# A change to a kernel

A Trainium2 kernel in raw Bass. Each change is traced through the code before it is run; then its result is given, and at the end why.

## The inputs

From the reference program:

~~~python
D_MODEL = 1024
BATCH = 1
SEQ = 512
DEPTH = 1
CHUNK = 64
N_LEFT_CHUNKS = 8
BAND = (N_LEFT_CHUNKS + 1) * CHUNK
A_HEADS = 8
A_HEAD_DIM = 64
A_WIDTH = A_HEADS * A_HEAD_DIM
REL_CLIP = 256
B_HEADS = 8
B_HEAD_DIM = 64
B_WIDTH = B_HEADS * B_HEAD_DIM
IDX_HEADS = 8
IDX_DIM = 32
TOPK_MAX = 256
Q_BLOCK = 128
ROPE_THETA = 500000.0
ROT_DIM_B = B_HEAD_DIM // 4
ROT_DIM_IDX = IDX_DIM // 4
EPS = 1e-6
NEG = -1e30
SPLIT_SIZES = (
    A_WIDTH, A_WIDTH, A_WIDTH, A_WIDTH,
    B_WIDTH, B_HEAD_DIM, B_HEAD_DIM, B_WIDTH,
    IDX_HEADS * IDX_DIM, IDX_DIM, IDX_HEADS,
    D_MODEL, D_MODEL,
)
IN_WIDTH = sum(SPLIT_SIZES)
DEPTH_2 = 2
N_MIXERS = 2
N_A_LAYERS = (DEPTH_2 + 1) // 2
N_B_LAYERS = DEPTH_2 // 2
HG_HEADS = 6
HG_KDIM = 128
HG_VDIM = 128
HG_CHUNK = 64
HG_F = HG_HEADS * HG_KDIM
HG_V = HG_HEADS * HG_VDIM
MLA_HEADS = 6
MLA_Q_LORA = 384
MLA_KV_LORA = 256
MLA_NOPE = 128
MLA_ROPE = 64
MLA_QK = MLA_NOPE + MLA_ROPE
MLA_VDIM = 128
ROPE_THETA_2 = 10000.0
MIX_W = 768
def setup_inputs(seed=0):
    out = dict(first_inputs(seed))
    for name, value in second_inputs(seed + 1).items():
        if name != "x":
            out[name + "_2"] = value
    return out
def setup_inputs(seed=0):
    import zlib
    import numpy as np
    out = dict(_drawn_inputs(seed))
    spreads = {}
    factors = {'norm_gain': 3.452,
     'b_merge': 8.0,
     'rel_bias': 5.569,
     'mix_norm_g_2': 3.402,
     'ffn_norm_g_2': 2.84,
     'mem_norm_g_2': 8.0,
     'mem_q_norm_g_2': 8.0,
     'mem_k_norm_g_2': 8.0,
     'conv_b_2': 2.913,
     'hg_lb_logits_2': 2.902,
     'hg_out_norm_g_2': 4.622,
     'mla_qa_norm_g_2': 8.0,
     'mla_kva_norm_g_2': 8.0,
     'mla_q_norm_g_2': 8.0,
     'mla_k_norm_g_2': 8.0}
    for name, (base, spread) in spreads.items():
        noise = np.random.default_rng([zlib.crc32(name.encode()), seed]).standard_normal(out[name].shape)
        drawn = base * np.exp(spread * noise) if base else spread * noise
        out[name] = __import__('jax').numpy.asarray(drawn.astype(out[name].dtype))
    for name, factor in factors.items():
        out[name] = (out[name] * factor).astype(out[name].dtype)
    return out
~~~

## The kernel

This version passes the check below. Parts that the changes do not touch are left out, as marked.

~~~python
import itertools
from contextlib import ExitStack
import numpy as np
import concourse.bass as bass
from concourse import mybir
F32 = mybir.dt.float32
F32R = mybir.dt.float32r
I32 = mybir.dt.int32
I8 = mybir.dt.int8
ALU = mybir.AluOpType
ACT = mybir.ActivationFunctionType
P = 128
TOK = 512
NT = TOK // P
D = 1024
KD = D // P
# ... lines 17 to 22 left out
DH = 64
# ... lines 24 to 26 left out
MEM = 256
HG = 6
LEVELS = [64, 32, 16, 8, 4, 2, 1]
MLH = 6
FF = 22
RING = 4
# ... lines 33 to 45 left out
        self.slabs, self.banks, self.kts, self.empties = slabs, banks, kts, empties
        self.done = slabs[-1] + 1
    def bank(self, t=0):
        return PLACE[self.banks[t]]
def plan_stream():
    jobs, emptied, place, before, n, u, at_ = {}, [], [], [], 0, 0, 0
# ... lines 52 to 57 left out
        for _ in range(nbank):
# ... lines 59 to 128 left out
JOBS, EMPTIED, PLACE, BEFORE, NSLAB = plan_stream()
# ... lines 130 to 136 left out
    for group, names, parts, m, nt in (("mk", [f"mk{l}{k}" for l in range(2) for k in range(2)], 1, 2, MEM // P),
                                       ("qm0", ["qm00", "qm01"], 1, 2, NT), ("hoa", ["ho0", "ho1", "ho2"], 1, 1, NT),
                                       ("hob", ["ho3", "ho4"], 1, 1, NT), ("hoc", ["ho5"], 1, 1, NT),
                                       ("cq", ["cq"], 3, 1, NT), ("ckv", ["ckv"], 2, 1, NT),
                                       ("qm1", ["qm10", "qm11"], 1, 2, NT), ("qn", [f"qn{h}" for h in range(MLH)], 2, 1, NT),
                                       ("kn", [f"kn{h}" for h in range(MLH)], 1, 1, NT)):
# ... lines 143 to 161 left out
def build(nc, stream, xt_in, memt_in, pars, convp, consts, rope_tabs, toep, masks8, resets, cz_in, pos_in, out):
    with ExitStack() as ctx:
# ... lines 164 to 176 left out
        WL = at("WL", [P, SPLIT, SLAB], 72, F32R)
        CONST = at("CONST", [P, 7, P], 80)
        IDENT, ONES, BONES, ROTB, ROTI, ROTM, CHB = (CONST[:, i, :] for i in range(7))
# ... lines 180 to 183 left out
        SB = at("SB", [P, 2, TOK], 90)
        PB = at("PB", [P, 3, TOK], 94)
        PT = at("PT", [P, 2, TOK], 100)
        SQ = at("SQ", [P, 2, TOK], 104)
        RS = at("RS", [P, TOK], 108)
        TMP = at("TMP", [P, 2, TOK], 110)
# ... lines 190 to 230 left out
        HK, HQ = HKQ[:, 0:HG, :], HKQ[:, HG:2 * HG, :]
        HV = at("HV", [P, NT, HG * P], A0 + 44)
# ... lines 233 to 237 left out
        QX = at("QX", [P, TOK], A0 + 76)
# ... lines 239 to 241 left out
        GH = at("GH", [P, FF, TOK], A0 + 0, F32R)
# ... lines 243 to 262 left out
        YLM = at("YLM", [P, 2, TOK], A0 + 68, F32R)
# ... lines 264 to 269 left out
        SC = [bank(f"SC{i}") for i in range(2)]
        TB = bank("TB")
        OB = bank("OB")
        DB = [DBS[:, i, :] for i in range(4)] + [TB[:, :]]
        RB = [TB, OB]
        RH = [RS, SB[:, 1, :]]
        LOGIT = (SC[0], SC[1], TB, OB)
        RELU = (SB[:, 0, :], SB[:, 1, :], PB[:, 0, :], PB[:, 1, :])
        SUMS_AT = {"mk": (SC[0], 0), "qm0": (SC[0], 16), "hoa": (TB, 16), "hob": (TB, 32), "hoc": (TB, 40),
# ... lines 279 to 293 left out
        raw_in = [sem(f"raw_in{i}") for i in range(RING)]
        hi_done = sem("hi_done")
        lo_done = sem("lo_done")
        slab_used = sem("slab_used")
# ... lines 298 to 312 left out
        hs_rb = sem("hs_rb")
# ... lines 314 to 346 left out
        hs_done = sem("hs_done")
# ... lines 348 to 354 left out
        lv_cp = sem("lv_cp")
# ... lines 356 to 380 left out
        PROB = (PB[:, 0, :], PB[:, 1, :], PB[:, 2, :], RS[:, :])
# ... lines 382 to 434 left out
        segments, g = {}, 0
# ... lines 436 to 448 left out
        def _(sp):
# ... lines 450 to 457 left out
            with sp.Fori(1, NSLAB // RING) as it:
                for j in range(RING):
                    sp.wait_ge(lo_done, it * RING + (j - RING + 1))
# ... lines 461 to 467 left out
        def _(pool):
            def low(j, n):
                s = j % SPLIT
                pool.wait_ge(hi_done, n + 1)
                nc.gpsimd.tensor_tensor(WL[:, s, :], RAW[:, j, :], WH[:, s, :].bitcast(F32),
                                        ALU.subtract).then_inc(lo_done, 1)
            def lows(first, end):
                a, b = -(-first // RING), end // RING
                for n in range(first, a * RING):
                    low(n % RING, n)
                with pool.Fori(a, b) as it:
                    for j in range(RING):
                        low(j, it * RING + j)
                for n in range(b * RING, end):
                    low(n % RING, n)
            s0 = JOBS["hg0"].slabs[0]
            lows(0, JOBS["za7"].done + SPLIT)
            lows(JOBS["za7"].done + SPLIT, s0)
            pool.wait_ge(decays_ready, 1)
            pool.wait_ge(exp_done, segments["m0"][-1][1]["g"] + 1)
            for h in range(HG):
                b = HB[:, h, :]
                for l in range(8):
# ... lines 491 to 498 left out
                        ev = e.rearrange("p (n s m) -> p n s m", s=2, m=m)
                        ref = bv[:, :, 0, m - 1:m].broadcast_to([P, TOK // (2 * m), m])
                        nc.gpsimd.tensor_tensor(ev[:, :, 1, :], bv[:, :, 1, :], ref, ALU.subtract)
                        nc.gpsimd.tensor_tensor(ev[:, :, 0, :], ref, bv[:, :, 0, :], ALU.subtract).then_inc(lv_e, 1)
                    else:
# ... lines 504 to 513 stand in the diff
        def _(pe):
            mm = nc.tensor.matmul
            def wait_empty(u):
                if BEFORE[u] is not None:
                    who, c = EMPTIED[BEFORE[u]]
                    pe.wait_ge(act_emptied if who == "act" else dve_emptied, c)
            def feature_job(*args, **kw):
                for _ in feature_tiles(*args, **kw):
                    pass
            def feature_tiles(name, hi, lo, n=TOK, xready=None, inputs=None):
                job = JOBS[name]
                u = job.banks[0]
                wait_empty(u)
                o = DB[job.bank()][:, 0:n]
                for k in range(job.kts):
                    sl = job.slabs[k // 8]
                    s, c = sl % SPLIT, slice(P * (k % 8), P * (k % 8) + P)
                    if k % 8 == 0:
                        pe.wait_ge(lo_done, sl + 1)
                    if xready is not None:
                        pe.wait_ge(xl_done, xready + k + 1)
                    if inputs is not None:
                        pe.wait_ge(*inputs(k))
                    mm(o, WH[:, s, c], hi(k), start=(k == 0), stop=False)
                    mm(o, WH[:, s, c], lo(k), start=False, stop=False)
                    last = mm(o, WL[:, s, c], hi(k), start=False, stop=(k == job.kts - 1))
                    if k % 8 == 7 or k == job.kts - 1:
                        last.then_inc(slab_used, 1)
                    yield
            def packed_job(name, operands):
                for _ in packed_tiles(name, operands):
                    pass
            def packed_tiles(name, operands):
# ... lines 547 to 550 left out
                for a, (hi, lo) in enumerate(operands):
                    wait_empty(job.banks[a])
                    o = DB[job.bank(a)][:, :]
                    for k in range(job.kts):
# ... lines 555 to 558 left out
                        last = mm(o, WL[:, s, c], hi(k), start=False, stop=(k == job.kts - 1))
                    if a == len(operands) - 1:
                        last.then_inc(slab_used, 1)
# ... lines 562 to 565 left out
            def token_tiles(name, hi, lo, n, tiles=NT, xready=None):
                job = JOBS[name]
                per = job.kts // len(job.slabs)
                for j, sl in enumerate(job.slabs):
                    pe.wait_ge(lo_done, sl + 1)
                    s = sl % SPLIT
                    for kk in range(per):
                        k = j * per + kk
                        if xready is not None:
                            pe.wait_ge(xl_done, xready + k + 1)
                        for t in range(tiles):
                            if k == 0:
                                wait_empty(job.banks[t])
                            o = DB[job.bank(t)][:, 0:n]
                            c, ts = slice(n * kk, n * kk + n), slice(P * t, P * t + P)
                            mm(o, hi(k)[:, ts], WH[:, s, c], start=(k == 0), stop=False)
                            mm(o, lo(k)[:, ts], WH[:, s, c], start=False, stop=False)
                            last = mm(o, hi(k)[:, ts], WL[:, s, c], start=False, stop=(k == job.kts - 1))
                        if kk == per - 1:
                            last.then_inc(slab_used, 1)
                        yield
            def xh(k):
                return XH[:, k, :]
            def xl(k):
                return XL[:, k, :]
            def sum_cols(o, sq, mat, start=True, stop=True, step=None):
                m, nt = mat.shape[-1], sq.shape[-1] // P
                for t in range(nt):
                    c = t * (step or m)
                    last = mm(o[:, c:c + m], sq[:, P * t:P * t + P], mat, start=start and t == 0,
                              stop=stop and t == nt - 1)
                return last
            def spread(o, src):
                for t in range(src.shape[-1] // P):
                    last = mm(o[:, P * t:P * t + P], src[:, P * t:P * t + P], IDENT, start=True, stop=True)
                return last
            def norm_sum(q, n=TOK):
                pe.wait_ge(acc_done, ACC[q] + (KD - 1 if q in SQB else 1))
                if q == 3:
                    sum_cols(SC[0][:, 4:8], TMP[:, 1, 0:n], ONES[:, 0:1]).then_inc(ss_done, 1)
                else:
                    sum_cols(SC[0], PB[:, 0 if q in SQB else 2, 0:n], ONES[:, 0:1]).then_inc(ss_done, 1)
            def norm_spread(q, n=TOK):
                pe.wait_ge(rs_ready, q + 1)
                if q == 3:
# ... lines 611 to 617 stand in the diff
                for k in range(n + 3):
                    if k < n:
                        pair = seg[k]
                        if pair[0]["scored"] > 0:
                            pe.wait_ge(bm_done, pair[0]["scored"])
                        for a in range(len(pair[0]["qk"])):
                            for s in pair:
# ... lines 625 to 631 stand in the diff
                        pe.wait_ge(pt_done, pair[0]["g"] // 2 + 1)
                        if pair[0]["first"] and pair[1]["left"]:
                            pe.wait_ge(o_out, pair[1]["left"])
                        nv = len(pair[0]["v"])
                        _, pt = flipped(pair[0])
                        for t in range(nv):
                            for e, s in enumerate(pair):
                                last = mm(s["o"], s["v"][t], pt[:, e, P * t:P * t + P], start=(t == 0), stop=(t == nv - 1))
                        last.then_inc(pv_done, 1)
                    if 2 <= k < n + 2:
                        pair = seg[k - 2]
                        if pair[0]["g"]:
                            pe.wait_ge(pt_done, pair[0]["g"] // 2)
                        tb, _ = flipped(pair[0])
                        for e, s in enumerate(pair):
                            pe.wait_ge(nrm_done, s["g"] + 1)
                            for t in range(s["w"] // P):
                                last = nc.tensor.transpose(tb[:, e, P * t:P * t + P], PROB[s["g"] % 4][:, P * t:P * t + P], IDENT)
                        last.then_inc(tr_done, 1)
            def rotate(r, mat, src, ready):
# ... lines 652 to 654 left out
                mm(RB[r % 2 if r < 8 else 0][:, :], mat, src, start=True, stop=True).then_inc(rot_done, 1)
            def emptied(name, by=act_emptied):
                return by, EMPTIED[JOBS[name].banks[-1]][1]
            def head_sum(group, a, part=0):
                q0, names, m, nt = GROUPS[group]
                bank_, c0 = SUMS_AT[group]
                idxs = HEADS[names[a]][1]
                c = c0 + m * nt * a
                o, idx = bank_[:, c:c + m * nt], idxs[part]
                mat = BONES[:, 0:P:DH] if m == 2 else ONES[:, 0:1]
                sq = (TMP[:, int(names[a][2]) % 2, :] if group[:2] == "ho" else square_at(idx))[:, 0:P * nt]
                pe.wait_ge(hs_sq, idx + 1)
                if group == "qn":
                    o = bank_[:, c0 + 8 * (a // 2) + (a % 2) * (part == 0):c0 + 8 * (a // 2) + 8]
                    mat = BONES[:, 0:P:DH] if part else mat
                    sum_cols(o, sq, mat, part == 0 and a == 0, part == 1 and a == MLH - 2, 2).then_inc(hs_ss, 1)
                else:
                    sum_cols(o, sq, mat, part == 0, part == len(idxs) - 1).then_inc(hs_ss, 1)
# ... lines 673 to 683 stand in the diff
            norm_spread(0)
            feature_job("vbiw", xh, xl, xready=0)
            feature_job("iq0", xh, xl)
            pe.wait_ge(*emptied("vbiw"))
            for t in range(NT):
                last = nc.tensor.transpose(TB[:, 128 * t:128 * t + 72], SQ[0:72, 1, P * t:P * t + P], IDENT[0:72, 0:72])
            last.then_inc(vb_turned, 1)
            for k in ("iq1", "ik", "kb"):
                feature_job(k, xh, xl)
            pe.wait_ge(tabs_in, 16 * 6)
            pe.wait_ge(vb_turned, 2)
            rotate(0, ROTI, IQ[:, 0, :], emptied("iq0"))
            rotate(1, ROTI, IQ[:, 1, :], emptied("iq1"))
            feature_job("qa0", xh, xl)
            rotate(2, ROTI, IK[:, :], emptied("ik"))
            rotate(3, ROTB, KBT[:, :], emptied("kb"))
            feature_job("qa1", xh, xl)
# ... lines 701 to 703 left out
            for i in range(1, NT):
                for four in range(IDXH // 4):
                    if n:
                        pe.wait_ge(irelu_done, n)
                    for h in range(4):
                        r = slice(IDXD * h, IDXD * h + IDXD)
                        mm(LOGIT[h][:, 0:P * (i + 1)], IQ[r, four, P * i:P * i + P], IK[r, 0:P * (i + 1)],
                           start=True, stop=True).then_inc(ilog_done, 1)
                        n += 1
                    feature_job(fill[n // 4 - 1], xh, xl)
            token_job("va", xh, xl, 512)
            for g in ("qb", "ga", "gb"):
                for k in range(4):
                    feature_job(f"{g}{k}", xh, xl)
                    if g == "gb":
                        rotate(4 + k, ROTB, QB[:, k, :], emptied(f"qb{k}"))
# ... lines 720 to 726 stand in the diff
                if k == 0:
                    pe.wait_ge(o_out, 8)
                packed_job(f"pab{k}", [(lambda j: YAH[:, j, :], lambda j: YAL[:, j, :]),
                                       (lambda j: YBH[:, j, :], lambda j: YBL[:, j, :])])
            pe.drain().then_inc(arena_free, 1)
            for k in range(KD):
                feature_job(f"o1_{k}", lambda j: MH[:, j, :], lambda j: ML[:, j, :],
                            inputs=(lambda j: (zb_used, j + 1)) if k == 0 else None)
                if k == 0:
                    norm_sum(1, MEM)
                if k == 2:
                    norm_spread(1, MEM)
            def memory_halves(l):
                return lambda j: MXH[:, j, MEM * l:MEM * l + MEM], lambda j: MXL[:, j, MEM * l:MEM * l + MEM]
            for k in range(2):
                feature_job(f"mk0{k}", *memory_halves(0), n=MEM, xready=XLB[1])
            norm_sum(2)
            norm_sum(3)
            token_job("mv0", *memory_halves(0), MEM, tiles=2)
            for k in range(2):
                feature_job(f"mk1{k}", *memory_halves(1), n=MEM, xready=XLB[1] + KD)
            pe.wait_ge(std_done, 4)
            for a in range(2):
                head_sum("mk", a)
            token_job("mv1", *memory_halves(1), MEM, tiles=2)
# ... lines 752 to 754 left out
            feature_job("qm00", xh, xl, inputs=lambda j: emptied(f"o1_{j}", dve_emptied))
            for a in range(2, 4):
                head_sum("mk", a)
            feature_job("qm01", xh, xl)
            for k in range(HG):
                feature_job(f"hf{k}", xh, xl)
                if k == 0:
                    for a in range(4):
                        head_spread(f"mk{a // 2}{a % 2}")
                if k == 1:
                    for a in range(2):
                        head_sum("qm0", a)
                if k == 3:
                    for a in range(2):
                        head_spread(f"qm0{a}")
# ... lines 770 to 776 stand in the diff
                for l in range(10):
                    if h and l == 6:
                        if h == 4:
                            pe.wait_ge(hs_std, HEADS["ho2"][0] + 1)
                        head_sum(*(("hoa", h - 1) if h <= 3 else ("hob", h - 4)))
                    if (h, l) in SPREAD_AT:
                        a = SPREAD_AT.index((h, l))
                        if a:
                            pe.wait_ge(hs_done, HEADS[f"ho{a - 1}"][0] + 1)
                        head_spread(f"ho{a}", DB[1])
                    if n >= 2:
                        pe.wait_ge(lv_cp, n - 1)
                    o = SC[n % 2]
                    pe.wait_ge(lv_w, n + 1)
                    for t in range(NT):
                        c = slice(P * t, P * t + P)
                        if l < 7:
                            later = PB[:, n % 3, c].rearrange("p (n s m) -> p n s m", s=2, m=LEVELS[l])[:, :, 1, :]
                            last = mm(o[:, DH * t:DH * t + DH], PB[:, n % 3, c], later, start=True, stop=True)
                        elif l == 7:
                            last = mm(o[:, c], HK[:, h, c], HQ[:, h, c], start=True, stop=True)
                    if l == 8:
                        for a, (j, i) in enumerate(((0, 1), (1, 2), (2, 3))):
                            mm(o[:, P * a:P * a + P], KX[:, P * j:P * j + P], QX[:, P * i:P * i + P], start=True, stop=True)
                        last = mm(o[:, 3 * P:4 * P], KX2[:, 0, :], QX[:, 2 * P:3 * P], start=True, stop=True)
                    if l == 9:
                        mm(o[:, 0:P], KX2[:, 1, :], QX[:, 3 * P:4 * P], start=True, stop=True)
                        last = mm(o[:, P:2 * P], KX2[:, 2, :], QX[:, 3 * P:4 * P], start=True, stop=True)
                    last.then_inc(lv_mm, 1)
                    n += 1
                    if l == 0:
                        gate = feature_tiles(f"hg{h}", xh, xl)
                    for _ in range(GATE_AT.count(l)):
# ... lines 810 to 825 stand in the diff
            first, second = (feature_tiles(f"wo0{k}", lambda j: YH[:, WO0[j], :],
                                           lambda j: YL[:, YLSLOT[WO0[j]], :] if WO0[j] < HG else YLM[:, WO0[j] - HG, :],
                                           inputs=output_ready) for k in range(2))
            for _ in range(2):
                next(first)
            head_spread("ho3", DB[2])
            head_spread("ho4", DB[3])
            for _ in range(3):
# ... lines 834 to 836 left out
            for _ in range(5):
                next(second)
            head_spread("ho5", SC[0])
            for _ in itertools.chain(first, second):
                pass
            def tail(l, hi, lo, ni, inputs, jobs=range(KD)):
                for k in jobs:
                    feature_job(f"wo{l}{k}", hi, lo, inputs=inputs if k == 0 else None)
                feature_job(f"ua{l}_0", xh, xl, inputs=lambda j: emptied(f"wo{l}{j}", dve_emptied))
                norm_sum(ni)
                for k, _ in enumerate(feature_tiles(f"ub{l}_0", xh, xl)):
                    if k == 3:
                        norm_spread(ni)
                feature_job(f"ua{l}_1", xh, xl)
                feature_job(f"ub{l}_1", xh, xl)
                ja = JOBS[f"ua{l}_0"]
                s0, u0 = ja.slabs[0], ja.banks[0]
                d0 = EMPTIED[u0 - 4][1]
                with pe.Fori(1, FF // 2) as it:
                    for j in range(4):
                        pe.wait_ge(dve_emptied, it * 4 + (d0 + j))
                        pe.wait_ge(lo_done, it * 4 + (s0 + j + 1))
                        s = (s0 + j) % SPLIT
                        for k in range(KD):
# ... lines 861 to 864 left out
                            last = mm(o, WL[:, s, c], xh(k), start=False, stop=(k == KD - 1))
                        last.then_inc(slab_used, 1)
                jd = JOBS[f"dn{l}0"]
                s0, u0 = jd.slabs[0], jd.banks[0]
                d0 = EMPTIED[BEFORE[u0]][1]
                with pe.Fori(0, KD // 4) as it:
                    for j in range(4):
                        pe.wait_ge(dve_emptied, it * 4 + (d0 + j))
                        o = DB[j][:, :]
                        for k in range(FF):
# ... lines 875 to 882 left out
                            last = mm(o, WL[:, s, c], GH[:, k, :], start=False, stop=(k == FF - 1))
                            if k % 8 == 7 or k == FF - 1:
                                last.then_inc(slab_used, 1)
# ... lines 886 to 940 left out
            sum_cols(SC[0][:, 72:76], PB[:, 2, :], BONES[:, 0:1]).then_inc(kpe_ss, 1)
# ... lines 942 to 970 left out
        def _(act):
            A = nc.scalar.activation
            split_next = [0]
            def high(n, turn=0, turns=0):
                if n >= SPLIT:
                    act.wait_ge(slab_used, turn * turns + (n - SPLIT + 1))
                act.wait_ge(raw_in[n % RING], turn * (16 * turns // RING) + 16 * (n // RING + 1))
                A(WH[:, n % SPLIT, :], RAW[:, n % RING, :], ACT.Copy).then_inc(hi_done, 1)
# ... lines 979 to 982 left out
            def job_ready(name):
                split_past(name)
                act.wait_ge(slab_used, JOBS[name].done)
# ... lines 986 to 988 left out
            def norm_squares(ni, src, ready, n=TOK, tiles=range(KD)):
                for k in tiles:
# ... lines 991 to 993 left out
                    A(SQ[:, k % 2, 0:n] if k else PB[:, 0, 0:n], src(k), ACT.Square).then_inc(sq_done, 1)
            def norm_std(ni, n=TOK):
# ... lines 996 to 1002 left out
                A(NR[:, 0:n // P, 0], SC[0][:, 0:n // P], ACT.Sqrt, scale=1.0 / D, bias=col("eps")).then_inc(std_done, 1)
# ... lines 1004 to 1020 left out
            def head_square(idx, src, n=TOK):
# ... lines 1022 to 1027 left out
                A(square_at(idx)[:, 0:n], src, ACT.Square).then_inc(hs_sq, 1)
            def group_std(group, scale, eps):
# ... lines 1030 to 1035 left out
                bank_, c = SUMS_AT[group]
# ... lines 1037 to 1039 left out
            def attention(seg, after=None, ending=None):
                n = len(seg)
                for k in range(n + 1):
                    if k == n and ending is not None:
                        ending()
                    if k < n:
                        for s in seg[k]:
                            g = s["g"]
                            act.wait_ge(bm_done, g + 1)
                            if g >= 4:
                                act.wait_ge(tr_done, g // 2 - 1)
                            A(PROB[g % 4][:, 0:s["w"]], SHIFT[g % 4][:, 0:s["w"]], ACT.Exp, scale=-1.0,
                              bias=ST[:, g % 4:g % 4 + 1], accum_out=ST[:, 8 + g % 4:9 + g % 4]).then_inc(exp_done, 1)
                            if after is not None:
                                after(s)
                    if k >= 1:
                        s = seg[k - 1][0]
                        act.wait_ge(tr_done, s["g"] // 2 + 1)
                        if s["g"]:
                            act.wait_ge(pv_done, s["g"] // 2)
                        tb, pt = flipped(s)
                        A(pt, tb, ACT.Copy).then_inc(pt_done, 1)
# ... lines 1062 to 1109 left out
            def next_bias(s):
                done, at_ = divmod(s["g"] // 2 - 5, 4)
# ... lines 1112 to 1118 left out
            act.wait_ge(pv_done, segments["ab"][-1][0]["g"] // 2 + 1)
            for a in range(2):
                act.dma_start(MRAW[a][:, :, :], memt_in[:, 4 * a:4 * a + 4, :]).then_inc(mem_in, 16)
            for k in range(KD):
# ... lines 1123 to 1131 left out
                A(PB[:, 1, MEM * (k % 2):MEM * (k % 2) + MEM] if k else PB[:, 0, 0:MEM], memory(k), ACT.Square).then_inc(sq_done, 1)
            act.wait_ge(arena_free, 1)
            act.wait_ge(lb_done, 1)
            for k in range(KD):
                for a in range(3 * k, min(3 * k + 3, 2 * KD)):
                    l, j = a // KD, a % KD
                    A(MXH[:, j, MEM * l:MEM * l + MEM], memory(j), ACT.Identity, scale=col(f"mem{l}", j)).then_inc(xh_done, 1)
# ... lines 1139 to 1150 left out
            def memory_squares(l):
                for k in range(2):
                    act.wait_ge(dve_emptied, EMPTIED[JOBS[f"mk{l}{k}"].banks[0]][1])
# ... lines 1154 to 1166 left out
            group_std("mk", 1.0 / DH, 0)
# ... lines 1168 to 1170 left out
            for k in range(HG):
# ... lines 1172 to 1178 left out
            for k in range(HG):
                act.wait_ge(act_emptied, EMPTIED[JOBS[f"hf{k}"].banks[0]][1])
                A(HB[:, k, :], HB[:, k, :], ACT.Ln, scale=LBC[:, 30 + k:31 + k], bias=LBC[:, 24 + k:25 + k]).then_inc(hf_ln, 1)
            for k in range(HG):
                split_past(f"hq{k}")
                act.wait_ge(rscaled, HG + k + 1)
                A(HQ[:, k, :], DB[JOBS[f"hq{k}"].bank()], ACT.Silu).then_inc(act_emptied, 1)
            def values(k):
                for t in range(NT):
                    A(HV[:, t, 384 * k:384 * k + 384], DB[JOBS[f"hv{k}"].bank(t)][:, 0:384], ACT.Identity,
# ... lines 1189 to 1200 stand in the diff
                values(1)
                act.wait_ge(act_emptied, EMPTIED[JOBS["hv1"].banks[-1]][1])
                act.wait_ge(lv_e, 1)
                A(EX[0][:, :], SB[:, 0, :], ACT.Exp).then_inc(lv_x, 1)
            attention(segments["m0"], next_slab, values_and_first_level)
            def head_out(h):
                act.wait_ge(ho_mm, h + 1)
                A(HQ[:, h, :], OB[:, :], ACT.Copy).then_inc(ho_out, 1)
                act.wait_ge(ho_out, h + 1)
                square(h, HQ[:, h, :])
            def square(use, src):
                if use >= 2:
                    act.wait_ge(hs_ss, HEADS[f"ho{use - 2}"][1][0] + 1)
                A(TMP[:, use % 2, :], src, ACT.Square).then_inc(hs_sq, 1)
            def output_high(h, bank_):
                act.wait_ge(out_made, h + 1)
                A(YH[:, h, :], bank_, ACT.Copy).then_inc(yh_made, 1)
            def gate_tanh(h):
                act.wait_ge(rscaled, 2 * HG + h + 1)
                A(HGT[:, h, :], DB[JOBS[f"hg{h}"].bank()], ACT.Tanh, scale=0.5).then_inc(hg_tanh, 1)
            for h in range(HG):
# ... lines 1222 to 1253 left out
            def tail(l, ni):
# ... lines 1255 to 1259 left out
                s0, u0, base = ja.slabs[0], ja.banks[0], FF * l
# ... lines 1261 to 1273 left out
                s0 = JOBS[f"dn{l}0"].slabs[0]
# ... lines 1275 to 1338 left out
        def _(dve):
            V = nc.vector
            chain = [0]
            def link(ins):
                chain[0] += 1
                ins.then_inc(dve_chain, 1)
                dve.wait_ge(dve_chain, chain[0])
# ... lines 1346 to 1357 left out
            def norm(ni, srcs, halfway=None):
# ... lines 1359 to 1366 left out
                for a in range(len(srcs) + 1):
                    if a == KD and halfway is not None:
                        halfway()
                    if a < len(srcs):
                        src, gain, _ = srcs[a]
                        if base + a >= 2:
                            dve.wait_ge(xl_done, base + a - 1)
                        V.scalar_tensor_tensor(TMP[:, a % 2, 0:n], src, gain, SC[1][:, 0:n], ALU.mult, ALU.mult).then_inc(xt_done, 1)
# ... lines 1375 to 1381 left out
            def split_out(hi, lo, src, signal=None):
                link(V.tensor_copy(hi, src))
                last = V.tensor_tensor(lo, src, hi.bitcast(F32), ALU.subtract)
                if signal is None:
                    link(last)
                else:
                    last.then_inc(signal, 1)
# ... lines 1389 to 1395 left out
            def late_low(k, dk, b, gain, sums=((SC[1], SQ),)):
# ... lines 1397 to 1401 left out
                for bank_, sq in sums:
                    last = V.tensor_tensor(bank_[:, :], bank_[:, :], sq[:, b % 2, :], ALU.add)
                last.then_inc(squared, 1)
            def group_roots(group):
                g, names, m, nt = GROUPS[group]
# ... lines 1407 to 1409 left out
            def head_copy(group, a, dst=None):
                g, names, m, nt = GROUPS[group]
                q = HEADS[names[a]][0]
                if dst is None:
                    dst = RH[q % 2]
                    if q >= 2:
                        dve.wait_ge(hs_rb, q - 1)
                w = m * nt
                c = slice(w * a, w * a + w)
                if group == "qn":
                    c = slice(8 * (a // 2) + a % 2, 8 * (a // 2) + 8, 2)
                V.tensor_copy(dst[:, 0:P * nt].rearrange("p (t n) -> p t n", n=P // m),
# ... lines 1422 to 1428 stand in the diff
                p, src = s["grp"], s["bank"][:, :]
                if s["kind"] in "ab":
                    gate, hi, lo = (GA, YAH, YAL) if s["kind"] == "a" else (GB, YBH, YBL)
                    t = p
                    link(V.tensor_tensor(TMP[:, 0, :], src, gate[:, p, :], ALU.mult))
                    src = TMP[:, 0, :]
                    yield
                else:
                    hi, lo, t = {"m0": (YH, YL, 6 + p), "m1": (YH1, YL1, 6 + p), "l": (YH1, YL1, p)}[s["kind"]]
                link(V.tensor_copy(hi[:, t, :], src))
                yield
                low = YLM[:, p, :] if s["kind"] == "m0" else lo[:, t, :]
                V.tensor_tensor(low, src, hi[:, t, :].bitcast(F32), ALU.subtract).then_inc(o_out, 1)
                if src is not s["bank"]:
                    dve.wait_ge(o_out, s["group"] + 1)
            def attention(seg, beside=None, keep=False):
                n, leaving = len(seg), []
                def normalise(pair):
                    for s in pair:
                        g = s["g"]
                        dve.wait_ge(exp_done, g + 1)
                        V.reciprocal(ST[:, 16 + g % 4:17 + g % 4], ST[:, 8 + g % 4:9 + g % 4]).then_inc(sums_done, 1)
                    for s in pair:
                        g, p = s["g"], PROB[s["g"] % 4][:, 0:s["w"]]
                        dve.wait_ge(sums_done, g + 1)
                        V.tensor_scalar(p, p, ST[:, 16 + g % 4:17 + g % 4], None, ALU.mult).then_inc(nrm_done, 1)
                for k in range(n + 4):
                    for _ in range(4 if beside is not None and k >= 2 else 0):
                        next(beside, None)
                    if 2 <= k < n + 2:
                        normalise(seg[k - 2])
                    if k < n:
                        for s in seg[k]:
                            g = s["g"]
                            if s["kind"] == "a" and s["first"]:
                                dve.wait_ge(toep_in[s["grp"] % 2], 16 * (1 + s["grp"] // 2))
                            dve.wait_ge(qk_done, g + 1)
                            if g >= 4:
                                dve.wait_ge(exp_done, g - 3)
                            V.tensor_tensor_reduce(out=SHIFT[g % 4][:, 0:s["w"]], in0=s["score"][:, 0:s["w"]], in1=s["bias"],
                                                   scale=-1.0, scalar=3.0e38, op0=ALU.add, op1=ALU.min,
                                                   accum_out=ST[:, g % 4:g % 4 + 1]).then_inc(bm_done, 1)
                    if k >= 4:
                        leaving += [group_out(s) for s in seg[k - 4] if s["last"]]
                    while leaving and seg[0][0]["kind"][0] == "m" and next(leaving[0], "left") != "left":
                        pass
                    for _ in range(6 if seg[0][0]["kind"] == "l" else 2):
                        if leaving and next(leaving[0], "left") == "left":
                            leaving.pop(0)
                for group in () if keep else leaving:
                    for _ in group:
                        pass
                dve.wait_ge(tr_done, seg[-1][0]["g"] // 2 + 1)
                return itertools.chain(*leaving)
# ... lines 1483 to 1534 left out
            for k in range(KD):
                j = JOBS[f"pab{k}"]
                dve.wait_ge(slab_used, j.done)
# ... lines 1538 to 1549 left out
            for k in range(KD):
                j = JOBS[f"o1_{k}"]
                dve.wait_ge(slab_used, j.done)
# ... lines 1553 to 1571 left out
            V.tensor_copy(TMP[:, 1, :], OB[:, :]).then_inc(acc_done, 1)
            def memory_keys(l):
                for k in range(2):
                    j = JOBS[f"mk{l}{k}"]
                    dve.wait_ge(slab_used, j.done)
                    V.tensor_tensor(MKT[l][:, k, :], DB[j.bank()][:, 0:MEM], ROOTM[:, :], ALU.mult).then_inc(dve_emptied, 1)
# ... lines 1578 to 1581 left out
            link(V.tensor_tensor(ST[:, 4:8], SC[0][:, 4:8], ST[:, 20:24], ALU.mult))
# ... lines 1583 to 1586 left out
            for src, dst in ((24, RS), (20, TMP[:, 0, :])):
                V.tensor_copy(dst[:, 0:TOK].rearrange("p (t n) -> p t n", n=P),
                              ST[:, src:src + 4].rearrange("p (t o) -> p t o", o=1).broadcast_to([P, NT, P])).then_inc(rs_ready, 1)
# ... lines 1590 to 1592 left out
            link(V.tensor_copy(ROOT2[:, :], SC[1][:, :]))
            dve.wait_ge(rs_spread, 4)
            for k in range(KD):
                link(V.tensor_tensor(X[:, k, :], X[:, k, :], OB[:, :], ALU.mult))
            def root_scaled(name):
                dve.wait_ge(slab_used, JOBS[name].done)
                b = DB[JOBS[name].bank()]
                V.tensor_tensor(b, b, ROOT2[:, :], ALU.mult).then_inc(rscaled, 1)
            for k in range(2):
# ... lines 1602 to 1613 stand in the diff
            for k in (1, 2):
                root_scaled(f"hf{k}")
            group_roots("qm0")
            for k in range(2):
                head_copy("qm0", k)
            root_scaled("hf3")
            for k in range(2):
                r = head_root(f"qm0{k}")
                V.scalar_tensor_tensor(QM[:, k, :], QM[:, k, :], col("mq0"), r, ALU.mult, ALU.mult).then_inc(hs_done, 1)
            for k in (4, 5):
                root_scaled(f"hf{k}")
# ... lines 1625 to 1631 stand in the diff
            link(V.tensor_copy(MSK[:, :], MSKI[:, :]))
# ... lines 1633 to 1638 stand in the diff
                V.scalar_tensor_tensor(HGT[:, h, :], HGT[:, h, :], 1.0, DB[JOBS[f"hg{h}"].bank()], ALU.add, ALU.mult
                                       ).then_inc(dve_emptied, 1)
            def output_made(h, bank_):
                dve.wait_ge(hs_rb, HEADS[f"ho{h}"][0] + 1)
                link(V.scalar_tensor_tensor(bank_, HQ[:, h, :], LBC[:, 0:1], bank_, ALU.mult, ALU.mult))
                dve.wait_ge(dve_emptied, EMPTIED[JOBS[f"hg{h}"].banks[0]][1])
                V.tensor_tensor(bank_, bank_, HGT[:, h, :], ALU.mult).then_inc(out_made, 1)
            def output_low(h, bank_):
                dve.wait_ge(yh_made, h + 1)
                V.tensor_tensor(YL[:, YLSLOT[h], :], bank_, YH[:, h, :].bitcast(F32), ALU.subtract).then_inc(hs_done, 1)
            for h in range(HG):
# ... lines 1650 to 1672 left out
                def place(l):
                    n = 10 * h + l
                    dve.wait_ge(lv_mm, n + 1)
                    if n:
                        dve.wait_ge(lv_cp, n)
# ... lines 1678 to 1682 left out
                    if l < 7:
                        m = LEVELS[l]
                        V.copy_predicated(PT[:, h % 2, :].rearrange("p (t n s m) -> p t n s m", t=NT, s=2, m=m)[:, :, :, 1, :],
                                          MSK[:, DH * l:DH * l + DH].rearrange("p (t n m) -> p t n m", t=1, m=m
                                                                               ).broadcast_to([P, NT, DH // m, m]),
                                          s[:, 0:DH * NT].rearrange("p (t n m) -> p t n m", t=NT, m=m)).then_inc(lv_cp, 1)
                    elif l == 7:
                        V.copy_predicated(PT[:, h % 2, :].rearrange("p (t n) -> p t n", t=NT),
                                          MSK[:, DH * 7:].rearrange("p (t n) -> p t n", t=1).broadcast_to([P, NT, P]),
                                          s[:, :].rearrange("p (t n) -> p t n", t=NT)).then_inc(lv_cp, 1)
                    else:
                        a, b_ = (0, 4) if l == 8 else (4, 6)
                        V.tensor_copy(AX[:, a:b_, :].rearrange("p t n -> p (t n)"), s[:, 0:P * (b_ - a)]).then_inc(lv_cp, 1)
                for t in range(10):
                    if 1 <= t <= 8:
                        weigh(t - 1)
                    if h == 0 and t == 2:
                        dve.wait_ge(pv_done, segments["m0"][-1][0]["g"] // 2 + 1)
# ... lines 1701 to 1734 left out
            def tail(l, ni, gain):
                link(V.memset(SC[1][:, :], 0.0))
                for k in range(KD):
                    j = JOBS[f"wo{l}{k}"]
                    dve.wait_ge(slab_used, j.done)
# ... lines 1740 to 1742 left out
                V.tensor_copy(PB[:, 2, :], SC[1][:, :]).then_inc(acc_done, 1)
# ... lines 1744 to 1747 left out
                s0, u0, base, c0 = ja.slabs[0], ja.banks[0], FF * l, chain[0]
                d0 = EMPTIED[u0][1]
                V.drain().then_inc(cv_g, 2)
                with dve.Fori(0, FF // 2) as it:
                    for jj in range(2):
                        pair = it * 2 + (base + jj)
                        for e, dst in ((0, SB), (1, PB)):
                            j = 2 * jj + e
                            dve.wait_ge(slab_used, it * 4 + (s0 + j + 1))
# ... lines 1757 to 1776 left out
                s0, u0 = jd.slabs[0], jd.banks[0]
                if l == 0:
                    link(V.memset(SC[1][:, :], 0.0))
                with dve.Fori(0, KD // 4) as it:
                    for j in range(4):
                        dve.wait_ge(slab_used, it * 12 + (s0 + 3 * j + 3))
# ... lines 1783 to 1790 left out
            V.tensor_copy(PB[:, 2, :], SC[1][:, :]).then_inc(acc_done, 1)
# ... lines 1792 to 1794 left out
            def scaled_out(name, dst):
                dve.wait_ge(slab_used, JOBS[name].done)
# ... lines 1797 to 1873 left out
def host_layout(inputs):
# ... lines 1875 to 1878 left out
    qa, ka, va, ga, qb, kb, vb, gb, iq, ik, iw, za, zb = (w_in[:, o[i]:o[i + 1]] for i in range(13))
# ... lines 1880 to 1890 left out
    def token(name, w):
        t, slabs = tiles(w), JOBS[name].slabs
# ... lines 1893 to 2022 left out
~~~

## The check

Each version is built for the chip and then run in the instruction-level simulator with its race detector on. The run must end, and the outputs must be finite and agree with the reference within bounds. A version can fail by a data race, a semaphore race, a deadlock, NaN or inf, wrong values, a read of memory that it has not written, or a refusal by the build. The simulator fills memory that was never written with NaN and refuses most reads of bytes that still belong to an earlier tile. The race detector takes semaphore waits and drains, with what follows from them, as order. Queue order serves between TensorE's matmuls and transposes, except in the row-tile case below; on another engine it does not order a compute instruction's write after an earlier compute instruction's read, whatever the distance. It also counts as data races, when nothing orders them, two engines on one PSUM bank and 32-partition quadrant, reads included; two matmuls from different row tiles of one tiling mode into one bank and quadrant; and two Pool instructions in which different Q7 cores both read or both write the same 16 partitions, the cores being counted from each operand's start partition. A wait on an engine's compute instruction covers its earlier compute instructions. Most reads of SBUF or PSUM bytes last written under another tensor's name are refused, padding included.

## Change 1, to the kernel above

~~~diff
--- before.py
+++ after.py
@@ -504,10 +504,10 @@
                         bv = b.rearrange("p (n m) -> p n m", m=P)
                         nc.gpsimd.tensor_tensor(e.rearrange("p (n m) -> p n m", m=P),
                                                 bv[:, :, P - 1:P].broadcast_to([P, NT, P]), bv, ALU.subtract).then_inc(lv_e, 1)
-                    if l == 1:
-                        low((s0 + h + (h > 0)) % RING, s0 + h + (h > 0))
-                    if h == 0 and l == 4:
-                        low((s0 + 1) % RING, s0 + 1)
+                    if h == 0 and l == 1:
+                        low(s0 % RING, s0)
+                    if l == 7:
+                        low((s0 + h + 1) % RING, s0 + h + 1)
             lows(s0 + 7, JOBS["uv1"].done + SPLIT)
             lows(JOBS["uv1"].done + SPLIT, NSLAB)
         @block.tensor
@@ -611,7 +611,7 @@
                     spread(OB, TMP[:, 0, 0:n]).then_inc(rs_spread, 1)
                 else:
                     spread(SC[1], RS[:, 0:n]).then_inc(rs_spread, 1)
-            def attention(seg, banks_read, beside=None, pieces=1):
+            def attention(seg, banks_read, beside=None, pieces=lambda k: 2 * (k >= 2)):
                 n = len(seg)
                 for wait in banks_read:
                     pe.wait_ge(*wait)
@@ -625,7 +625,7 @@
                                 last = mm(s["score"][:, 0:s["w"]], *s["qk"][a], start=(a == 0), stop=(a == len(s["qk"]) - 1))
                                 if a == len(s["qk"]) - 1:
                                     last.then_inc(qk_done, 1)
-                    for _ in range(pieces if beside is not None and k >= 2 else 0):
+                    for _ in range(pieces(k) if beside is not None else 0):
                         next(beside, None)
                     if k >= 3:
                         pair = seg[k - 3]
@@ -673,11 +673,14 @@
             def head_spread(name, bank_=None):
                 q = HEADS[name][0]
                 pe.wait_ge(hs_bc, q + 1)
-                if q >= 2 and name[:2] != "ho":
+                if q >= 4 and name[:2] != "ho":
                     pe.wait_ge(hs_done, q - 1)
                 group = name[:2] if name[:2] in GROUPS else name[:3] if name[:3] in GROUPS else name
                 n = TOK if group[:2] == "ho" else P * GROUPS[group][3]
                 src = HB[:, int(name[2]), :] if group[:2] == "ho" else RH[q % 2]
+                if group == "mk":
+                    c = slice(MEM * (q % 2), MEM * (q % 2) + MEM)
+                    bank_, src = (SC[1], OB)[q // 2][:, c], RH[q // 2][:, c]
                 spread(bank_ if bank_ is not None else (SC[1], OB)[q % 2], src[:, 0:n]).then_inc(hs_rb, 1)
             pe.wait_ge(consts_in, 16 * 2)
             norm_sum(0)
@@ -720,7 +723,7 @@
             pe.wait_ge(roped, 8)
             pe.wait_ge(irelu_done, n)
             pe.wait_ge(*emptied("va"))
-            attention(segments["ab"], [emptied("gb3")], itertools.chain(*(feature_tiles(f"za{k}", xh, xl) for k in range(KD))), 2)
+            attention(segments["ab"], [emptied("gb3")], itertools.chain(*(feature_tiles(f"za{k}", xh, xl) for k in range(KD))))
             assert JOBS["zb0"].bank() != 3
             for k in range(KD):
                 feature_job(f"zb{k}", xh, xl)
@@ -770,7 +773,8 @@
             for k in range(HG):
                 feature_job(f"hq{k}", xh, xl)
             pe.wait_ge(hs_done, HEADS["qm01"][0] + 1)
-            attention(segments["m0"], [], itertools.chain(*(token_tiles(f"hv{k}", xh, xl, 384) for k in range(2))), 2)
+            attention(segments["m0"], [], itertools.chain(*(token_tiles(f"hv{k}", xh, xl, 384) for k in range(2))),
+                      lambda k: (0, 2, 2, 2, 2, 2, 2, 2, 1, 1, 0)[k])
             n = 0
             pe.wait_ge(*emptied("hv1"))
             for h in range(HG):
@@ -810,16 +814,20 @@
                         next(gate)
                     if l == 8:
                         next(gate, None)
-                pe.wait_ge(lv_cp, n)
+                pe.wait_ge(lv_cp, n - 2)
                 if h:
                     pe.wait_ge(ho_out, h)
                 else:
                     pe.wait_ge(o_out, 10)
                 slot = {(0, 1): 0, (1, 2): 1, (2, 3): 2, (0, 2): 3, (1, 3): 4, (0, 3): 5}
                 for i in range(NT):
-                    for j in range(i + 1):
+                    for j in range(i, -1, -1):
+                        if (j, i) == (0, 1):
+                            pe.wait_ge(lv_cp, n - 1)
+                        if (j, i) == (1, 3):
+                            pe.wait_ge(lv_cp, n)
                         a = PT[:, h % 2, P * i:P * i + P] if j == i else AX[:, slot[j, i], :]
-                        last = mm(OB[:, P * i:P * i + P], HV[:, j, P * h:P * h + P], a, start=(j == 0), stop=(j == i))
+                        last = mm(OB[:, P * i:P * i + P], HV[:, j, P * h:P * h + P], a, start=(j == i), stop=(j == 0))
                 last.then_inc(ho_mm, 1)
             def output_ready(j):
                 return (hs_done, HEADS[f"ho{WO0[j]}"][0] + 1) if WO0[j] < HG else (o_out, WO0[j] + 3)
@@ -1189,12 +1197,12 @@
                       scale=ST[:, 24 + t:25 + t]).then_inc(act_emptied, 1)
             def next_slab(s):
                 k = s["g"] // 2 - segments["m0"][0][0]["g"] // 2
-                if s["g"] % 2 and k >= 2:
-                    while split_next[0] <= JOBS["hv0"].slabs[0] + k + (k == 7):
+                if s["g"] % 2 and k >= 1:
+                    while split_next[0] <= JOBS["hv0"].slabs[0] + k + 1:
                         high(split_next[0])
                         split_next[0] += 1
-                if s["g"] % 2 and k == 5:
-                    job_ready("hv0")
+                if s["g"] % 2 and k == 4:
+                    act.wait_ge(slab_used, JOBS["hv0"].done)
                     values(0)
             def values_and_first_level():
                 act.wait_ge(slab_used, JOBS["hv1"].done)
@@ -1422,7 +1430,9 @@
                               HR[:, g % 2, c, :].broadcast_to([P, w, P // m])).then_inc(hs_bc, 1)
             def head_root(name, n=TOK):
                 q = HEADS[name][0]
-                dve.wait_ge(hs_rb, q + 1)
+                dve.wait_ge(hs_rb, q - q % 2 + 2 if name[:2] == "mk" else q + 1)
+                if name[:2] == "mk":
+                    return (SC[1], OB)[q // 2][:, MEM * (q % 2):MEM * (q % 2) + MEM]
                 return (SC[1], OB)[q % 2][:, 0:n]
             def group_out(s):
                 dve.wait_ge(pv_done, s["g"] // 2 + 1)
@@ -1602,12 +1612,10 @@
                 dve.wait_ge(slab_used, JOBS[f"qm0{k}"].done)
                 V.tensor_tensor(QM[:, k, :], DB[JOBS[f"qm0{k}"].bank()], ROOT2[:, :], ALU.mult).then_inc(dve_emptied, 1)
             group_roots("mk")
-            head_copy("mk", 0)
-            head_copy("mk", 1)
+            for a in range(4):
+                head_copy("mk", a, RH[a // 2][:, MEM * (a % 2):MEM * (a % 2) + MEM])
             root_scaled("hf0")
             for a in range(4):
-                if 1 <= a < 3:
-                    head_copy("mk", a + 1)
                 l, k = a // 2, a % 2
                 r = head_root(f"mk{l}{k}", MEM)
                 V.scalar_tensor_tensor(MKT[l][:, k, :], MKT[l][:, k, :], col(f"mk{l}"), r, ALU.mult, ALU.mult).then_inc(hs_done, 1)
@@ -1625,7 +1633,8 @@
             dve.wait_ge(hg_in, 32)
             dve.wait_ge(lb_done, 1)
             for k in range(HG):
-                root_scaled(f"hq{k}")
+                if k % 2 == 0:
+                    root_scaled(f"hq{k // 2}")
                 dve.wait_ge(hf_ln, k + 1)
                 link(V.tensor_scalar(HK[:, k, :], HK[:, k, :], LBC[:, 18 + k:19 + k], None, ALU.mult))
                 link(V.tensor_tensor_scan(HB[:, k, :], RESET[:, :], HB[:, k, :], 0.0, ALU.mult, ALU.add))
@@ -1633,6 +1642,8 @@
             link(V.memset(PT[:, 1, :], 0.0))
             link(V.tensor_scalar(LBC[:, 0:1], col("onorm"), 0.5, None, ALU.mult))
             V.drain().then_inc(decays_ready, 1)
+            for k in range(3, HG):
+                root_scaled(f"hq{k}")
             memory_out = attention(segments["m0"], keep=True)
             def gate(h):
                 dve.wait_ge(hg_tanh, h + 1)
~~~

### Trace

1. Hunks in order.
 - Pool: slab residuals `low(...)` move within the level loop (WL, RAW, `hi_done`, `lo_done`).
 - PE `attention`: `pieces` becomes a function of k.
 - `head_spread`: the four "mk" spreads use halves of SC[1]/OB and of RH; the `hs_done` wait starts at q >= 4.
 - PE "ab" call: drops the explicit 2.
 - PE "m0" call: an 11-entry tuple.
 - PE value product: `lv_cp` wait split in three, j order reversed, start/stop swapped.
 - ACT `next_slab`: highs one pair earlier, `values(0)` at k == 4.
 - DVE `head_root`, `head_copy`: "mk" halves.
 - DVE: `root_scaled("hq…")` spread out, three of them after `decays_ready`.

2. Pool. Old order of slabs: s0 at (0,1), s0+1 at (0,4), then s0+h+1 at (h,1). New: s0 at (0,1), s0+h+1 at (h,7), so s0+1 … s0+6. Each of s0..s0+6 is produced once and ascending, and `lows(s0 + 7, ...)` continues. `lo_done` counts still name slabs. Could the later position starve someone? hg{h} uses slab s0+h, made at Pool (h-1,7); PE wants it in iteration h, after it has consumed every level of h-1. Pool at (h-1,7) has by then issued all eight `lv_e` of that h, so the levels do not need the late `low`. SP's reload of the RAW slot needs a `low` four slabs back, far ahead. WL is [P, SPLIT, SLAB] in 8 KiB (72 to 80), so SPLIT is 2 with 1024-element slabs; the slot is free because `low` waits `hi_done` n+1 and `high(n)` waited `slab_used` n-1. The exact place of ACT's later highs is left out (1222-1253). Any such high that waits for hg{h+1} has to follow all of h's levels anyway.

3. Is the tuple long enough and do the pieces sum? Two slabs' worth of k-tiles: 1024-element slabs at 384 columns give per = 2, hence four slabs and eight yields per hv job, sixteen in all. The tuple sums to 7*2 + 1 + 1 = 16. The final `next` stops at the last yield, after `last.then_inc(slab_used, 1)`, so nothing is left unissued. Four heads by four token tiles give 8 pairs (the old `k == 7` agrees), and k runs 0..10: eleven entries. "ab" keeps 2 from k = 2 by the default.

4. Deadlock between ACT and PE in m0? PE step k (1..7) uses slab hv0+k-1. ACT step k runs `high(hv0+k+1)`, waiting `slab_used` >= hv0+k, which PE step k's pieces supply.
 - k = 1: PE needs hv0; ACT waits for slab 0, issued before PE's transposes. Nothing of ACT step 1's tail is needed by PE step 1.
 - k = 4: PE finishes hv0 (8 nexts). ACT does `high(hv0+5)`, which waits hv0+4 = hv0.done, then `values(0)`.
 - k = 5: PE enters hv1 and waits for the banks `values(0)` empties. ACT runs that in `after(s)`, before its copy of pair 3, which is the part needing PE step 5's transposes. No cycle.
 - k = 7: `high(hv0+8)` waits hv0+7, the slab of nexts 13 and 14, at PE step 7. Met.
 - Steps 8, 9: one piece each for slab hv0+7, whose high ran at ACT step 6. `ending()` waits hv1.done, issued in PE step 9 before its PV, and that PV needs only pair 6's copy from ACT step 7. It closes. `split_next` ends at s0+1, as before.

5. `job_ready` became a bare wait; does a split go missing? At k = 4 the loop has already run through hv0+5, which the old code reached at k = 5. No slab is skipped.

6. "mk" roots. DVE writes RS[0:256], RS[256:512], SB1[0:256], SB1[256:512], four `hs_bc`, with no wait on PE. Prior RS reader: the norm spread, covered by `dve.wait_ge(rs_spread, 4)`. The upper half of SB1 is new here. `square_at` is left out, but the only squares possibly still in flight are qm0's, 512 wide, which would have met the old lower-half write too; the mk squares precede the roots.

7. PE writes q=0,1 to SC[1] halves, q=2,3 to OB halves, without `hs_done`. Can DVE read SC[1] while PE writes its other half? `head_root` waits q - q%2 + 2: 2, 2, 4, 4. Both halves are written first. Later `start=True` clears only bits, not the first half's data, as the Trainium skill's PSUM page states. Earlier DVE reads of SC[1] and OB are linked before the first `hs_bc`.

8. Reuse by qm0: `head_copy` of q=4 into RS waits `hs_rb` 3, after the two RS spreads; q=5 into SB1 waits 4, after all four. The spread of q=4 into SC[1] waits `hs_done` 3, q=5 into OB waits 4; the mk reads of those banks are done. Slices are 256 wide on both operands, with one PSUM input each.

9. Value product, n = 10(h+1). First wait n-2: l = 0..7 placed, so PT is complete. (0,1) waits n-1: l = 8 wrote AX 0:4, covering slots 0, 1, 2, 3, used by (0,1), (1,2), (2,3), (0,2). (1,3) waits n: slots 4 and 5, with (0,3) after it. Column group i starts at j == i and stops at j == 0, groups one after another in OB, so no open group loses its bits. OB is guarded by `ho_out` h or `o_out` 10, both kept.

10. DVE hq. The order hf0..5, hq0..5 keeps `rscaled` numbering. hq0, hq1, hq2 come at k = 0, 2, 4. ACT's Ln loop finishes before any Silu, needing no hq scaling. hq3..5 precede DVE's attention, and Silu 5 feeds the bank hv0 may wait on, with no return edge. `decays_ready` fires earlier, but Pool also waits for the last m0 `exp_done`, which follows every Silu on ACT. The writes now earlier (HK, HB, MSK, PT, LBC) are not operands of hq3..5, which read XH, XL, WH, WL.

11. No fault found. The riskiest new access is DVE reading a half of SC[1] or OB beside PE writing the other half; `dve.wait_ge(hs_rb, q - q % 2 + 2 ...)` closes it. Left-out ACT and DVE lines leave small doubt. Forecast: it passes.

Verdict before the run: it passes the check (chance of passing: 86 in 100).

### Result

The version passed the check. It also gave the right result on a Trainium2 chip.

## Why change 1 passed

A near version failed with a data race:

~~~text
PsumBankConflict: PSUM bank conflict (core 0): DVE READ(SC1) and the earlier PE WRITE(SC1) both use PSUM bank 5, partitions 0-31, and nothing orders them: the earlier instruction is PE instruction #2188 and engine DVE is only synchronized with PE instructions through #2186.
Prior Instruction I-3095 :  PE Matmult out=[dt.float32@SC1_set+384:[[512, 128], [1, 128]]] in=[dt.float32@CONST_55_set:[[896, 128], [1, 128]], dt.float32@RS_64_set+384:[[512, 128], [1, 128]]] start_tensor_calc=True stop_tensor_calc=True tile_size=(128, 128) tile_position=(0, 0)  update:S[hs_rb]++1
[cut]
~~~

From that version to this one:

~~~diff
--- before.py
+++ after.py
@@ -1431,5 +1431,5 @@
             def head_root(name, n=TOK):
                 q = HEADS[name][0]
-                dve.wait_ge(hs_rb, q + 1)
+                dve.wait_ge(hs_rb, q - q % 2 + 2 if name[:2] == "mk" else q + 1)
                 if name[:2] == "mk":
                     return (SC[1], OB)[q // 2][:, MEM * (q % 2):MEM * (q % 2) + MEM]
~~~

The riskiest place is sharing one PSUM bank between two "mk" roots. The four spreads go to `(SC[1], OB)[q // 2][:, c]`, so q=0 and q=1 fill the two 256-column halves of SC[1], and q=2 and q=3 those of OB. PE issues q=1 without waiting for DVE to finish with q=0. The line that holds it is `dve.wait_ge(hs_rb, q - q % 2 + 2 ...)`, with values 2, 2, 4, 4: DVE reads a bank only after both spreads into it.

The near version waited `hs_rb, q + 1`, so q=0 waited 1. Its message names PE #2188, writing SC1+384 from RS_64+384 with `hs_rb`++: the second and last matmul of q=1. DVE was ordered only through #2186, which fits the last matmul of q=0. The DVE reader is likely the `V.scalar_tensor_tensor` on MKT for mk00; the message gives only its read of SC1.

The deciding rule is the check's: two engines on one bank and 32-partition quadrant, reads included. The Trainium skill's PSUM page says the same of the chip, at disjoint columns too. The near version's effect on a chip is not run.

The trace in hindsight. The forecast was right. Step 7 decided it: its waits 2, 2, 4, 4 recount, and it names the line whose absence made the near version race. Step 8 recounts as well: `hs_rb` 3 and 4, `hs_done` 3 and 4.

One wording is false. Step 3 opens with "Two slabs' worth of k-tiles"; the two hv jobs have sixteen k-tiles over eight slabs, two per slab, as its own sum of 16 then uses.

Step 2 (ACT's later highs) and step 6 (`square_at`) rested partly on left-out lines. The passing run settles both doubts for the simulator, and the correct chip result is consistent with it.

To carry over. When a change packs two results into column halves of one PSUM bank, and the writing engine does not wait for the read of the first half before it writes the second, check that the reading engine waits for the last write into the bank, not only for the write of the half it reads.
